# A change to a kernel

A Trainium2 kernel in Tile. Each change is traced through the code before it is run; then its result is given, and at the end why.

## The inputs

From the reference program:

~~~python
D_MODEL = 2048
BATCH = 1
SEQ = 512
DEPTH = 1
CHUNK = 64
Q_BLOCK = 128
HEAD_DIM = 64
N_HEADS_DIFF = D_MODEL // (4 * HEAD_DIM)
N_HEADS_SB = D_MODEL // (4 * HEAD_DIM)
N_HEADS_CH = D_MODEL // (4 * HEAD_DIM)
DIFF_WIDTH = N_HEADS_DIFF * 2 * HEAD_DIM
SB_WIDTH = N_HEADS_SB * HEAD_DIM
CH_WIDTH = N_HEADS_CH * HEAD_DIM
MIX_WIDTH = DIFF_WIDTH + SB_WIDTH + CH_WIDTH
QKV_WIDTH = 3 * MIX_WIDTH
LEFT_CHUNKS = 8
BAND = (LEFT_CHUNKS + 1) * CHUNK
MAX_REL = 128
N_REL = (CHUNK - 1) + MAX_REL + 1
D_FF = 5632
CONV_WIDTH = 3
NORM_EPS = 1e-6
SUBLN_EPS = 1e-5
kernel_name = 'hybrid_chunk_causal_diff_sb_band_encoder'
_drawn_inputs = setup_inputs
def setup_inputs(seed: int = 0) -> dict:
    key = jax.random.key(seed)
    ks = jax.random.split(key, 20)
    def nrm(k, shape, scale):
        return jax.random.normal(k, shape, jnp.float32) * scale
    def gain(k, shape):
        return 1.0 + nrm(k, shape, 0.05)
    return {
        'x': nrm(ks[0], (BATCH, SEQ, D_MODEL), 1.0),
        'attn_norm': gain(ks[1], (DEPTH, D_MODEL)),
        'w_qkv': nrm(ks[2], (DEPTH, D_MODEL, QKV_WIDTH), D_MODEL ** -0.5),
        'lambda_q1': nrm(ks[3], (DEPTH, HEAD_DIM), 0.1),
        'lambda_k1': nrm(ks[4], (DEPTH, HEAD_DIM), 0.1),
        'lambda_q2': nrm(ks[5], (DEPTH, HEAD_DIM), 0.1),
        'lambda_k2': nrm(ks[6], (DEPTH, HEAD_DIM), 0.1),
        'diff_subln': gain(ks[7], (DEPTH, 2 * HEAD_DIM)),
        'sb_norm': gain(ks[8], (DEPTH, N_HEADS_SB, HEAD_DIM)),
        'rel_bias': nrm(ks[9], (DEPTH, N_HEADS_CH, N_REL), 0.2),
        'ch_norm': gain(ks[10], (DEPTH, N_HEADS_CH, HEAD_DIM)),
        'w_o': nrm(ks[11], (DEPTH, MIX_WIDTH, D_MODEL), MIX_WIDTH ** -0.5),
        'ffn_norm': gain(ks[12], (DEPTH, D_MODEL)),
        'w_gate': nrm(ks[13], (DEPTH, D_MODEL, D_FF), D_MODEL ** -0.5),
        'w_up': nrm(ks[14], (DEPTH, D_MODEL, D_FF), D_MODEL ** -0.5),
        'conv_w': nrm(ks[15], (DEPTH, CONV_WIDTH, D_FF), CONV_WIDTH ** -0.5),
        'conv_b': nrm(ks[16], (DEPTH, D_FF), 0.02),
        'w_down': nrm(ks[17], (DEPTH, D_FF, D_MODEL), D_FF ** -0.5),
        'final_norm': gain(ks[18], (D_MODEL,)),
    }
def setup_inputs(seed=0):
    import zlib
    import numpy as np
    out = dict(_drawn_inputs(seed))
    spreads = {}
    factors = {'lambda_q1': 4.379,
     'lambda_k1': 3.175,
     'lambda_q2': 64.0,
     'sb_norm': 2.939,
     'ch_norm': 2.73,
     'conv_b': 6.856,
     'diff_subln': 4.242,
     'ffn_norm': 3.115}
    for name, (base, spread) in spreads.items():
        noise = np.random.default_rng([zlib.crc32(name.encode()), seed]).standard_normal(out[name].shape)
        drawn = base * np.exp(spread * noise) if base else spread * noise
        out[name] = jnp.asarray(drawn.astype(out[name].dtype))
    for name, factor in factors.items():
        out[name] = (out[name] * factor).astype(out[name].dtype)
    return out
~~~

## The kernel

This version passes the check below. Parts that the changes do not touch are left out, as marked.

~~~python
from contextlib import ExitStack
import concourse.bass as bass
import concourse.tile as tile
from concourse import mybir
from concourse.masks import make_identity
from concourse._compat import with_exitstack
F32 = mybir.dt.float32
F32R = mybir.dt.float32r
AF = mybir.ActivationFunctionType
ALU = mybir.AluOpType
PSUM = bass.MemoryType.PSUM
DRAM = bass.MemoryType.DRAM
P = 128
S = 512
D = 2048
KT = D // P
NB = S // P
HD = 64
NFT = 44
CH = 4
NCH = NFT // CH
NSEV = 40
NEG = -3.0e38
FAR = -(2.0**127)
SB_WAIT = 28
WARM = 22
NORM_EPS = 1e-6
SUBLN_EPS = 1e-5
LAM_INIT = 0.2
WID = [512, 384, 256, 128]
OFF = [128, 640, 1024, 0]
TRI = 1280
PAD = 128
C_AN, C_FN, C_LN, C_CB, C_CW, C_SUB, C_SB, C_CH, C_END = 0, 16, 32, 48, 92, 224, 225, 229, 233
@with_exitstack
def trunk(ctx, tc, xT, wqkv, wo, wo15, wgu, wd, par, lam4, rel, out):
    nc = tc.nc
    sync, act, dve, pool, pe = nc.sync, nc.scalar, nc.vector, nc.gpsimd, nc.tensor
    ctx.enter_context(tc.manual_schedule(engines={mybir.EngineType.PE}))
    const = ctx.enter_context(tc.tile_pool(name="const", bufs=1))
    wraw = ctx.enter_context(tc.tile_pool(name="wraw", bufs=2))
    wspl = ctx.enter_context(tc.tile_pool(name="wspl", bufs=3))
    big = ctx.enter_context(tc.tile_pool(name="big", bufs=1))
    dram = ctx.enter_context(tc.tile_pool(name="dram", bufs=1, space=DRAM))
    ps_acc = ctx.enter_context(tc.tile_pool(name="ps_acc", bufs=4, space=PSUM))
    ps_att = ctx.enter_context(tc.tile_pool(name="ps_att", bufs=4, space=PSUM))
    def split(hi, lo, src):
        a = act.copy(out=hi, in_=src)
        d = dve.tensor_tensor(out=lo, in0=src, in1=hi.bitcast(F32), op=ALU.subtract)
        return a.ins, d.ins
    def mm3(o, l, r, start, stop, on=False):
        for i, (x, y) in enumerate(((0, 1), (1, 0), (0, 0))):
            pe.matmul(o, l[x], r[y], start=start and i == 0, stop=stop and i == 2, skip_group_check=on)
    def load_unit(src, to=None):
        raw = wraw.tile([P, 2048], F32, tag="raw", name="raw")
        sync.dma_start(raw, src)
        halves = []
        for h in range(2):
            if to is None:
                wh = wspl.tile([P, 1024], F32R, tag="wh", name="wh")
                wl = wspl.tile([P, 1024], F32R, tag="wl", name="wl")
# ... lines 62 to 66 left out
    def acc_bank(name="acc"):
        return ps_acc.tile([P, S], F32, tag="acc", name=name)
    def att_bank(name="att"):
        return ps_att.tile([P, S], F32, tag="att", name=name)
    def rsqrt(dst, ssq, n, eps, tmp, key, bufs=6, tag="t2", direct=False):
        w = ssq.shape[-1]
        v, y = [tmp.tile([P, S], F32, tag=tag, name=f"{name}_{key}", bufs=bufs)[:, 0:w] for name in "vy"]
# ... lines 74 to 78 left out
        act.activation(y, y, AF.Exp, scale=-0.5)
        q = tmp.tile([P, S], F32, tag=tag, name=f"q_{key}", bufs=bufs)[:, 0:w]
        act.activation(q, y, AF.Square)
        dve.scalar_tensor_tensor(out=q, in0=q, scalar=-0.5, in1=v, op0=ALU.mult, op1=ALU.mult)
        dst = q if dst is None else dst
        dve.scalar_tensor_tensor(out=dst, in0=q, scalar=1.5, in1=y, op0=ALU.add, op1=ALU.mult)
        return dst
    epsilon = const.tile([P, 1], F32, name="epsilon")
    pool.memset(epsilon, NORM_EPS)
    pt = const.tile([P, C_END], F32, name="pt")
    act.dma_start(pt, par)
    act.preload_act_table_set("natural_log_exp_and_others")
    y_dram = dram.tile([P, KT, S], F32, name="y_dram")
    x_dram = dram.tile([P, KT, S], F32, name="x_dram")
    ab_dram = dram.tile([P, 2, NSEV, S // 2], F32, name="ab_dram")
    t_dram = dram.tile([P, 4, NSEV // 2, S // 2], F32, name="t_dram")
    a_dram = dram.tile([P, NFT - NSEV, S], F32, name="a_dram")
# ... lines 96 to 100 left out
    s_dram = {key: dram.tile([P, 2048], F32, name="s_dram%d_%d_%d" % key) for key in s_parts}
    c_dram = dram.tile([P, NB, D], F32, name="c_dram")
    b_dram = dram.tile([P, KT // 2, 4, S // 2], F32, name="b_dram")
    def feature_tiles(tag, name, dtype=F32R):
        pairs = [big.tile([P, 2, S], dtype, tag=f"{tag}{j}", name=f"{name}{j}") for j in range(KT // 2)]
        return [t[:, i, :] for t in pairs for i in range(2)]
    hh, hl = feature_tiles("bh", "hh"), feature_tiles("bl", "hl")
    rs1 = const.tile([P, S], F32, tag="rs", name="rs1")
    rs1c = const.tile([P, NB], F32, name="rs1c")
    nlam = const.tile([P, 1], F32, name="nlam")
    subg = const.tile([P, 1], F32, name="subg")
    ident = const.tile([P, P], F32, name="ident")
    ones_r = const.tile([P, P], F32R, name="ones_r")
    ones = ones_r.bitcast(F32)
    pair1 = const.tile([P, P], F32R, name="pair1")
    def part(h, k):
        return h[0][k], h[1][k]
    h1 = (hh, hl)
    def project_T(halves, h, dst, ks=range(KT), first=0, last=KT - 1):
        for k in ks:
            wh, wl = halves[k // 8]
            c = (k % 8) * P
            mm3(dst, (wh[:, c : c + P], wl[:, c : c + P]), part(h, k), k == first, k == last)
    parted = []
    def start_up(tmp, places, load_next):
        units = [[], []]
        xs = []
        def load_w(u, h, piece=0, pieces=1):
            if h == piece == 0:
                raw[0] = wraw.tile([P, 2048], F32, tag="raw", name="raw")
            if piece == 0:
                wh = wspl.tile([P, 1024], F32R, tag="wh", name="wh")
                wl = wspl.tile([P, 1024], F32R, tag="wl", name="wl")
                units[u].append((wh, wl))
            wh, wl = units[u][h]
            n = 1024 // pieces
            src, dst = slice(h * 1024 + piece * n, h * 1024 + (piece + 1) * n), slice(piece * n, (piece + 1) * n)
            sync.dma_start(raw[0][:, src], wqkv[u, :, src])
            split(wh[:, dst], wl[:, dst], raw[0][:, src])
        def split_x(j, i):
            k = 2 * j + i
            gain = pt[:, C_AN + k : C_AN + k + 1]
            act.activation(hh[k], xs[j][:, i, :], AF.Copy, scale=gain)
            parted[:] = [
                dve.scalar_tensor_tensor(
                    out=hl[k], in0=xs[j][:, i, :], scalar=gain, in1=hh[k].bitcast(F32), op0=ALU.mult, op1=ALU.subtract
                ).ins
            ]
        raw = [None]
        ssum = tmp.tile([P, S], F32, tag="t2", name="ssum")
        for j in range(KT // 2):
            pool_, tag = places[j]
            xs.append(pool_.tile([P, 2, S], F32, tag=tag, name="xin"))
            if j == 0:
                for i in range(2):
                    sync.dma_start(xs[j][:, i, :], xT[:, i, :])
                    split_x(j, i)
                    load_w(0, 0, i, 4)
                for i in (2, 3):
                    load_w(0, 0, i, 4)
            else:
                sync.dma_start(xs[j], xT[:, 2 * j : 2 * j + 2, :])
                for i in range(2):
                    split_x(j, i)
                if j % 2 == 0:
                    load_w(j // 4, j // 2 % 2)
        load_next()
        for j in range(KT // 2):
            act.activation(xs[j], xs[j], AF.Square)
            if j > 0:
                dve.tensor_tensor(out=xs[0], in0=xs[0], in1=xs[j], op=ALU.add)
        dve.tensor_tensor(out=ssum, in0=xs[0][:, 0, :], in1=xs[0][:, 1, :], op=ALU.add)
        return units, ssum
    def input_scale(tmp, ssum):
        ssq = att_bank("ssq1")
        pe.matmul(ssq, ones, ssum, start=True, stop=True)
        rsqrt(rs1, ssq, D, NORM_EPS, tmp, "n1")
    def input_scale_columns():
        tr = att_bank("tr1")
        for i in range(NB):
            pe.transpose(out=tr[:, i * P : (i + 1) * P], in_=rs1[:, i * P : (i + 1) * P], identity=ident)
        dve.tensor_copy(rs1c, tr.rearrange("p (i t) -> p i t", t=P)[:, :, 0])
    def constants(tmp, khigh):
        make_identity(nc, ident)
        pool.memset(pair1.bitcast(F32), 0.0)
        pool.memset(pair1[0:HD, 0:HD].bitcast(F32), 1.0)
        pool.memset(pair1[HD:P, HD:P].bitcast(F32), 1.0)
        pool.memset(khigh[0][HD:P].bitcast(F32), 0.0)
        pool.memset(khigh[1][0:HD].bitcast(F32), 0.0)
        dist = tmp.tile([P, S], F32, tag="bias", name="dist", bufs=2)
        pool.iota(dist.bitcast(mybir.dt.int32), pattern=[[-1, S]], base=384, channel_multiplier=1)
        with tc.issue_after(parted[0]):
            dve.tensor_copy(dist, dist.bitcast(mybir.dt.int32))
        dve.scalar_tensor_tensor(out=dist, in0=dist, scalar=-1.0, in1=dist, op0=ALU.mult, op1=ALU.min)
        dve.memset(dist[0:HD, S - HD : S], NEG)
        scr = tmp.tile([P, S], F32, tag="t2", name="scr")
        lam_in = scr[:, 0 : 4 * HD].rearrange("p (a b) -> p a b", b=HD)
        lam_t = scr[:, 4 * HD : 6 * HD].rearrange("p (a b) -> p a b", b=HD)
        lam_s = scr[:, 6 * HD : 6 * HD + 2]
        sync.dma_start(scr[:, 0 : 4 * HD], lam4.partition_broadcast(P))
        dve.tensor_tensor(out=lam_t, in0=lam_in[:, 0::2, :], in1=lam_in[:, 1::2, :], op=ALU.mult)
        dve.tensor_reduce(out=lam_s, in_=lam_t, op=ALU.add, axis=mybir.AxisListType.X)
        act.activation(lam_s, lam_s, AF.Exp)
        dve.tensor_tensor(out=nlam, in0=lam_s[:, 1:2], in1=lam_s[:, 0:1], op=ALU.subtract)
        dve.tensor_scalar(out=nlam, in0=nlam, scalar1=-LAM_INIT, scalar2=None, op0=ALU.add)
        dve.tensor_scalar(out=subg, in0=pt[:, C_SUB : C_SUB + 1], scalar1=1.0 - LAM_INIT, scalar2=None, op0=ALU.mult)
        return dist
    y1 = [None, None]
    with ExitStack() as actx:
        qk = actx.enter_context(tc.tile_pool(name="qk", bufs=2))
        vp = actx.enter_context(tc.tile_pool(name="vp", bufs=4))
        tmp = actx.enter_context(tc.tile_pool(name="tmp", bufs=6))
        f5 = actx.enter_context(tc.tile_pool(name="f5", bufs=4))
        r10 = actx.enter_context(tc.tile_pool(name="r10", bufs=2))
        sm = actx.enter_context(tc.tile_pool(name="sm", bufs=3))
        LO, HI = slice(0, HD), slice(HD, P)
        khp = actx.enter_context(tc.tile_pool(name="khp", bufs=1))
        khigh = [khp.tile([P, S], F32R, tag=f"kh{c}", name=f"kh{c}") for c in range(2)]
        def values_unit(m, s, banks, halves):
            for kk in range(8):
                k = 8 * s + kk
                wh, wl = halves[kk // 4]
                c = (kk % 4) * 256
                for i in range(NB):
                    t = slice(i * P, (i + 1) * P)
                    mm3(
                        banks[i // 2][:, (i % 2) * 256 : (i % 2) * 256 + 256],
                        (hh[k][:, t], hl[k][:, t]),
                        (wh[:, c : c + 256], wl[:, c : c + 256]),
                        k == 0 and i % 2 == 0,
                        k == KT - 1 and i % 2 == 1,
                    )
                    if i % 2:
                        yield
        def values_out(m, banks):
            vs = []
            for g in range(2):
                if m < 4:
                    v = vp.tile([P, 2, NB, P], F32R, tag="v", name="v")
                    vs.append((v[:, 0], v[:, 1]))
                else:
                    v = vp.tile([P, NB, 5 * HD], F32R, tag="v", name="vv")
                    pool.memset(v[:, :, 2 * HD : 3 * HD].bitcast(F32), 0.0)
                    vs.append(v)
            for i in range(NB):
                r = rs1c[:, i : i + 1]
                for g in range(2):
                    o = (i % 2) * 256 + g * P
                    b = banks[i // 2][:, o : o + P]
                    if m < 4:
                        parts = [(vs[g][0][:, i, :], vs[g][1][:, i, :], b)]
                    else:
                        v = vs[g][:, i, :]
                        parts = [
                            (v[:, 3 * HD : 4 * HD], v[:, 4 * HD : 5 * HD], b[:, LO]),
                            (v[:, HD : 2 * HD], v[:, 0:HD], b[:, HI]),
                        ]
                    for vh, vl, b in parts:
                        act.activation(vh, b, AF.Copy, scale=r)
                        dve.scalar_tensor_tensor(
                            out=vl, in0=b, scalar=r, in1=vh.bitcast(F32), op0=ALU.mult, op1=ALU.subtract
                        )
            return vs
        def project_head(n, nxt):
            u = HEADS_AT + 2 * n
            q_bank, k_bank = acc_bank("q"), acc_bank("k")
            for j, bank in enumerate((q_bank, k_bank)):
                halves = nxt()
                for k in range(KT):
                    project_T(halves, h1, bank, (k,))
                    yield
                f = tmp.tile([P, S], F32, tag="t2", name="f")
                scale = HD**-0.5 if j == 0 else 1.0
                dve.scalar_tensor_tensor(out=f, in0=bank, scalar=scale, in1=rs1, op0=ALU.mult, op1=ALU.mult)
                a0 = qk.tile([P, S], F32R, tag=f"a0{j}", name=f"a0{j}")
                a1 = qk.tile([P, S], F32R, tag=f"a1{j}", name=f"a1{j}")
                if j == 0:
                    act.copy(out=a0[LO], in_=f[LO])
                    act.copy(out=a1[HI], in_=f[HI])
                    h0, h1_ = a0[LO], a1[HI]
                    l0, l1 = a0[HI], a1[LO]
                    qs = (a0, a1)
                else:
                    kh = khigh
                    act.copy(out=kh[0][LO], in_=f[LO])
                    act.copy(out=kh[1][HI], in_=f[HI])
                    h0, h1_ = kh[0][LO], kh[1][HI]
                    l0, l1 = a0[LO], a1[HI]
                    act.copy(out=a0[HI], in_=h0.bitcast(F32))
                    act.copy(out=a1[LO], in_=h1_.bitcast(F32))
                    ks = (a0, a1)
                dve.tensor_tensor(out=l0, in0=f[LO], in1=h0.bitcast(F32), op=ALU.subtract)
                dve.tensor_tensor(out=l1, in0=f[HI], in1=h1_.bitcast(F32), op=ALU.subtract)
            ready[n] = (qs, ks, kh)
        def parts():
            ts = [r10.tile([P, PAD + TRI], F32R, tag=t, name=t) for t in ("rh", "rl")]
            for t in ts:
                pool.memset(t[:, 0:PAD].bitcast(F32), 0.0)
            return [t[:, PAD:] for t in ts], [t for t in ts]
        def by_key(p, j):
            return (p[:, 0 : 2 * P], 2) if j == NB - 1 else (p[:, PAD + OFF[j] : PAD + OFF[j] + WID[j]], j)
        def block_scores(qkh, c, i, bank, strict=False):
            q, k, kh = qkh
            qt, kt = slice(i * P, (i + 1) * P), slice(0, max(i + 1, 2) * P)
            pe.matmul(bank[:, kt], q[c][:, qt], k[c][:, kt], start=True, stop=False)
            pe.matmul(bank[:, kt], q[c][:, qt], kh[c][:, kt], start=False, stop=not strict)
            if strict:
                w = P if i == 0 else 2 * P
                kt = slice((i + 1) * P - w, (i + 1) * P)
                pe.matmul(bank[:, kt], far[0], far[1][:, 2 * P - w :], start=False, stop=True)
        UOFF = [0, 128, 384, 768]
        def softmax_block(qkh, c, i, bias, dst, sums, n):
# ... lines 313 to 315 left out
            mx = sm.tile([P, 1], F32, tag="mx", name="mx")
# ... lines 317 to 328 left out
        def transposed(w):
            (ph, pl), p = parts()
            for j in reversed(range(NB)):
                bank = att_bank("tr")
                for i in range(j, NB):
                    o = UOFF[i] + j * P
                    pe.transpose(out=bank[:, (i - j) * P : (i - j + 1) * P], in_=w[:, o : o + P], identity=ident)
                t = slice(OFF[j], OFF[j] + WID[j])
                split(ph[:, t], pl[:, t], bank[:, 0 : WID[j]])
                yield 1
            return p
        def values_pair(c, v, p, c_tile, o):
            bank = att_bank("pv")
            first, second = (slice(3 * HD, 5 * HD), slice(2 * HD, 4 * HD)) if c == 0 else (slice(0, P), slice(HD, 3 * HD))
            for j in range(NB):
                (ph, i), (pl, _) = by_key(p[0], j), by_key(p[1], j)
                pe.matmul(bank[:, i * P : S], v[:, j, second], pl, start=j == 0, stop=False)
                pe.matmul(bank[:, i * P : S], v[:, j, first], ph, start=False, stop=j == NB - 1)
            rows, other = ((LO, HI), (HI, LO))[c]
            act.copy(out=c_tile[rows], in_=bank[other])
            dve.tensor_tensor(out=o[rows], in0=bank[rows], in1=c_tile[rows], op=ALU.add)
        def finish(o, summer, n, eps, gain, slot):
            sq = tmp.tile([P, S], F32, tag="t2", name="osq")
            squared = act.activation(sq, o, AF.Square).ins
            sh = tmp.tile([P, S], F32R, tag="t2", name="osh")
            sl = tmp.tile([P, S], F32R, tag="t2", name="osl")
# ... lines 355 to 360 left out
            def last():
                split(y1[0][slot], y1[1][slot], o)
# ... lines 363 to 375 left out
        def o_tile():
            return tmp.tile([P, S], F32, tag="t2", name="o")
        def diff_head(h, qkh, vs):
            bias = bias_diff
            dve.tensor_scalar(out=bias, in0=bias, scalar1=0.5, scalar2=None, op0=ALU.mult)
            w = f5.tile([P, TRI], F32, tag="f5", name="w")
            for i in reversed(range(NB)):
                n = (i + 1) * P
                pr = f5.tile([P, 2, S], F32, tag="f5", name="pr")
                sums = sm.tile([P, 2], F32, tag="sums", name="sums")
                for c in range(2):
                    softmax_block(qkh, c, i, bias, pr[:, c, 0:n], sums, c)
                r = sm.tile([P, 2], F32, tag="r", name="r")
# ... lines 389 to 413 left out
        def pair_out(vs, p0, p1, gain, slot):
            v = vs()
            o, ct = o_tile(), tmp.tile([P, S], F32, tag="t2", name="ct")
            values_pair(0, v, p0, ct, o)
            yield 2
            values_pair(1, v, p1, ct, o)
            yield 1
            yield from finish(o, pair1, HD, NORM_EPS, gain, slot)
        biases, rels = [], [rel[i] for i in range(8)]
        def load_bias():
            if rels:
                biases.append(tmp.tile([P, S], F32, tag="bias", name="rbias", bufs=2))
                b, r = biases[-1], rels.pop(0)
                dve.memset(b[0:HD, S - HD : S], NEG)
                act.dma_start(b[HD:P], r[HD:P])
                act.dma_start(b[0:HD, 0 : S - HD], r[0:HD, 0 : S - HD])
        def chunk_pair(p, qkh, vs):
            ws = []
            for c in range(2):
                bias = biases.pop(0)
                w = f5.tile([P, TRI], F32, tag="f5", name="w")
                ws.append(w)
                for i in reversed(range(NB)):
                    n = (i + 1) * P
                    sums = sm.tile([P, 2], F32, tag="sums", name="sums")
                    t = w[:, UOFF[i] : UOFF[i] + n]
                    softmax_block(qkh, c, i, bias, t, sums, 0)
                    r = sm.tile([P, 2], F32, tag="r", name="r")
# ... lines 442 to 451 left out
        def stick_pair(p, qkh, vs):
            zs = []
            for c in range(2):
                z = f5.tile([P, TRI], F32, tag="f5", name="z")
# ... lines 456 to 462 left out
                l = f5.tile([P, TRI], F32, tag="f5", name="l")
# ... lines 464 to 478 left out
        TOTAL = {diff_head: 30, stick_pair: 33 + SB_WAIT, chunk_pair: 39}
        NH, HEADS_AT = 16, 16
        ready, vtiles, pending, far = {}, {}, [], []
        def far_masks():
            t = tmp.tile([P, S], F32R, tag="bias", name="far", bufs=2)
            b = tmp.tile([P, S], F32, tag="t2", name="diagonal")
# ... lines 485 to 498 left out
        def unit_order():
            yield from (HEADS_AT, HEADS_AT + 1)
            for n in range(NH):
                if n + 1 < NH:
                    yield from (HEADS_AT + 2 * n + 2, HEADS_AT + 2 * n + 3)
                if n + 2 < NH:
                    yield n + 2
        def load_last():
            raw = wraw.tile([P, 4, P], F32, tag="raw", name="wlast")
            sync.dma_start(raw, wo15)
            wh = wspl.tile([P, 4, P], F32R, tag="wh", name="whl")
            wl = wspl.tile([P, 4, P], F32R, tag="wl", name="wll")
            split(wh, wl, raw)
            return wh, wl
# ... lines 513 to 515 left out
        def load_next():
            if order:
                src = order.pop(0)
                ahead.append(load_last() if src is None else load_unit(src))
        def nxt():
            load_next()
            return ahead.pop(0)
        def head(n):
            f, i = ((diff_head, n), (stick_pair, n - 8), (chunk_pair, n - 12))[(n >= 8) + (n >= 12)]
            return f(i, ready.pop(n), lambda: vtiles[n // 2][n % 2]), TOTAL[f]
        def following(n):
            yield from project_head(n + 1, nxt)
            m, s = (n + 2) // 2, n % 2
            if s == 0:
                vbanks[:] = [acc_bank("v0"), acc_bank("v1")]
            yield from values_unit(m, s, vbanks, nxt())
            if s == 1:
                vtiles[m] = values_out(m, vbanks)
        def weave(n, others, count, lead=0, slack=0, last=True):
            att, total = head(n)
            done, emitted = 0, lead
            for _ in range(lead):
                next(others)
            for w in att:
                done += w
                while emitted < count and (emitted - lead) * (total + slack) < done * (count - lead):
                    emitted += 1
                    next(others, None)
            for _ in others if last else ():
                pass
        def load_y(k, n):
            yi = wraw.tile([P, 4, S], F32, tag="raw", name="yi")
            sync.dma_start(yi[:, 0:n, :], y_dram[:, k : k + n, :])
            for i in range(n):
                split(y1[0][k + i], y1[1][k + i], yi[:, i, :])
        def first_outputs():
# ... lines 552 to 557 left out
            for _ in last:
                pass
            for u in range(4):
                halves = nxt()
                if u < 2:
                    wo_banks.extend([acc_bank("wo"), acc_bank("wo")])
                for k4 in range(8 * (u // 2), 8 * (u // 2) + 8, 4):
                    if u == 0:
                        load_y(k4 + 4, 4)
                    if u == 1 and k4 == 4:
                        load_y(12, 2)
                        pending.pop(0)()
                    for h in range(2):
                        for k in range(k4, min(k4 + 4, KT - 1)):
                            project_T([halves[h]] * 2, y1, wo_banks[u % 2 * 2 + h], (k,))
                            yield
        wo_banks = []
        vbanks = [acc_bank("v0"), acc_bank("v1")]
        pool.memset(ones, 1.0)
        idle = att_bank("idle")
        for _ in range(WARM):
            pe.matmul(idle[:, 0:P], ones_r, ones_r, start=True, stop=True)
        E = mybir.EngineType
        with tc.manual_schedule(engines={E.PE, E.DVE, E.Activation}):
            v_first, ssum1 = start_up(tmp, [(f5, "f5")] * 4 + [(r10, "rh"), (r10, "rl")] * 2, load_next)
        for s in range(2):
            for _ in values_unit(0, s, vbanks, v_first[s]):
                pass
        first = project_head(0, nxt)
        for _ in range(KT):
            next(first)
        bias_diff = constants(tmp, khigh)
        input_scale(tmp, ssum1)
        for _ in first:
            pass
        input_scale_columns()
        vtiles[0] = values_out(0, vbanks)
        for n in range(NH - 2):
            if n == 7:
# ... lines 597 to 600 left out
        last = first_outputs()
        weave(NH - 2, last, 46, last=False)
        weave(NH - 1, last, 46, 2, 14)
        pending.pop(0)()
        whl, wll = nxt()
        for m in range(4):
            mm3(wo_banks[m], (whl[:, m, :], wll[:, m, :]), part(y1, KT - 1), False, True)
    rs2 = const.tile([P, S], F32, tag="rs", name="rs2")
    h2p = ctx.enter_context(tc.tile_pool(name="h2p", bufs=1))
    ssum2 = h2p.tile([P, S], F32, tag="ssum", name="ssum2")
    h2 = []
    for n in "hl":
        pairs = [h2p.tile([P, 2, S], F32R, tag=f"h2{n}{j}", name=f"h2{n}{j}") for j in range(KT // 2)]
        h2.append([t[:, i, :] for t in pairs for i in range(2)])
    with ExitStack() as actx:
        st = actx.enter_context(tc.tile_pool(name="st2", bufs=3))
        def residual(m, bank):
            xr = st.tile([P, S], F32, tag="xr", name="xr")
# ... lines 619 to 621 left out
            xg = st.tile([P, S], F32, tag="t2", name="xg2")
# ... lines 623 to 626 left out
            sq = st.tile([P, S], F32, tag="t2", name="sq2")
# ... lines 628 to 639 left out
    with ExitStack() as actx:
        r4 = actx.enter_context(tc.tile_pool(name="r4", bufs=5))
        fp = actx.enter_context(tc.tile_pool(name="fp", bufs=2))
        gp = actx.enter_context(tc.tile_pool(name="gp", bufs=2))
        HS = S // 2
        def convolved(f, g):
            cv = fp.tile([P, S], F32, tag="cv", name="cv", bufs=1)
# ... lines 647 to 664 left out
        def new_g():
            g = gp.tile([P, 2 + 2 * S], F32, tag="g", name="g")
            pool.memset(g[:, 0:2], 0.0)
            return g, g[:, 2 + S : 2 + 2 * S]
        def store(f, u):
            if f < NSEV:
                pool.dma_start(ab_dram[:, :, f, :], u.rearrange("p (a b) -> p a b", b=HS))
            else:
                pool.dma_start(a_dram[:, f - NSEV, :], u)
        def tile_before(f):
            ts = [second[f % 2 * 2 + t][0].bitcast(F32)[:, 3, :] for t in range(2)]
            for t in range(2):
                sync.dma_start(ts[t], ab_dram[:, t, f - 4, :])
            return ts
        def token_sums(f, b11, b12, u, t12, t34):
            b21, b22 = u[:, 0:HS], u[:, HS:S]
            t1, t2, t3, t4 = t12[:, 0:HS], t12[:, HS:S], t34[:, 0:HS], t34[:, HS:S]
            dve.tensor_tensor(out=t1, in0=b11, in1=b12, op=ALU.subtract)
            dve.tensor_tensor(out=t3, in0=b22, in1=b12, op=ALU.subtract)
            for dst, x, y in ((t2, b22, t1), (t4, t2, b21)):
                dve.scalar_tensor_tensor(out=dst, in0=x, scalar=-1.0, in1=y, op0=ALU.mult, op1=ALU.subtract)
            for n, t in ((0, t12), (2, t34)):
                pool.dma_start(t_dram[:, n : n + 2, f // 8 * 4 + f % 4, :], t.rearrange("p (a b) -> p a b", b=HS))
# ... lines 688 to 702 left out
        def parts_of(pool_, tag, j, src, n):
            p = [pool_.tile([P, 4, HS], F32R, tag=f"{tag}{x}{j}", name=f"{tag}{x}{j}") for x in "hl"]
            split(p[0][:, 0:n, :], p[1][:, 0:n, :], src[:, 0:n, :])
            return p
        def sums(j):
            xt = r4.tile([P, 2, S], F32, tag="r", name="xt")
            b = r4.tile([P, 4, HS], F32, tag="r", name="b")
            t = r4.tile([P, 4, HS], F32, tag="r", name="t")
# ... lines 711 to 727 left out
        def blocks(j):
            b = r4.tile([P, 3, HS], F32, tag="r", name="b")
            sync.dma_start(b, b_dram[:, j, 1:4, :])
            return parts_of(h2p, "h2", j, b, 3)
        def strassen(f, first=False, last=False):
            half = slice(0, 1024), slice(1024, 2048)
            g, u = new_g()
            def block(name):
                return r4.tile([P, 1024], F32, tag="r", name=name)
            a21 = block("a21") if first else None
            a11 = block("a11")
            z = wraw.tile([P, 2, 1024], F32, tag="raw", name="z")
# ... lines 740 to 747 left out
            def later():
                a12, a22 = block("a12"), block("a22")
                sync.dma_start(a12, wgu[f, 0][:, half[1]])
                behind.append(sync.dma_start(a22, wgu[f, 1][:, half[1]]).ins)
                return a12, a22
            def halves(src):
                wh = wspl.tile([P, 1024], F32R, tag="wh", name="wh")
                wl = wspl.tile([P, 1024], F32R, tag="wl", name="wl")
                last_split[:] = split(wh, wl, src)
                return wh, wl
            def add(dst, x):
                dve.tensor_tensor(out=dst, in0=dst, in1=x, op=ALU.add)
            bank1, bank2 = acc_bank("c1"), acc_bank("c2")
            lo, hi = slice(0, HS), slice(HS, S)
            before, behind = None, []
            U = fp.tile([P, HS], F32, tag="U", name="U", bufs=2)
            X = fp.tile([P, HS], F32, tag="X", name="X", bufs=1)
            def product(w, comb, n, dst, start, stop):
                for k in range(8):
                    c = slice(k * P, (k + 1) * P)
                    h = comb[k]
                    mm3(dst, (w[0][:, c], w[1][:, c]), (h[0][:, n, :], h[1][:, n, :]), start and k == 0, stop and k == 7, True)
            def p1(start):
                product(w1, second, 0, bank1[:, lo], start, not start)
            def p6(start):
                product(w6, sums_, 1, bank1[:, hi], start, not start)
            def p57():
                product(halves(z[:, 0, :]), sums_, 0, bank2[:, lo], True, False)
                product(halves(z[:, 1, :]), sums_, 2, bank2[:, hi], False, True)
            def snap1():
                act.copy(out=U, in_=bank1[:, lo])
                dve.tensor_tensor(out=U, in0=bank1[:, hi], in1=U, op=ALU.add)
            def snap2():
                dve.tensor_tensor(out=X, in0=bank2[:, lo], in1=U, op=ALU.add)
                dve.tensor_tensor(out=u[:, hi], in0=bank2[:, hi], in1=X, op=ALU.add)
            def p2():
                product(w2, second, 1, bank1[:, lo], False, True)
                act.copy(out=g[:, 2 : 2 + HS], in_=bank1[:, lo])
            def p3(bank, alone):
                product(halves(a12), second, 2, bank[:, lo], alone, alone)
            def p4():
                product(halves(a22), sums_, 3, bank2[:, hi], False, True)
            def raw_product(w, rows, tok, dst, start):
                for k in range(8):
                    c = slice(k * P, (k + 1) * P)
                    h = part(h2, rows + k)
                    mm3(dst, (w[0][:, c], w[1][:, c]), (h[0][:, tok], h[1][:, tok]), start and k == 0, k == 7, True)
# ... lines 795 to 867 left out
        NPLAIN = 4
# ... lines 869 to 876 left out
    with ExitStack() as actx:
        rw = actx.enter_context(tc.tile_pool(name="rw", bufs=2))
        fe = actx.enter_context(tc.tile_pool(name="fe", bufs=2))
        ep = actx.enter_context(tc.tile_pool(name="ep", bufs=1))
        HS = S // 2
        with tc.issue_after(silu):
            act.preload_act_table_set("natural_log_exp_and_others")
        def pair(n, dtype=F32R, name="w"):
            pool_, tag, j = (big, "b", n) if n < 8 else (h2p, "h2", n - 8)
            return [pool_.tile([P, 1024], dtype, tag=f"{tag}{x}{j}", name=f"{name}{x}") for x in "hl"]
        def order_of(nb):
            first = (1, 6, 5, 7) if nb == 1 else (1, 5, 7, 6)
            return [(n, b) for b in range(nb) for n in first] + [(n, b) for n in (2, 3, 4) for b in range(nb)]
        PIECES = [(c, min(4, NSEV // CH - c) // 2) for c in range(0, NSEV // CH, 4)]
        early = [t for b in range(2) for t in pair(8 + b, F32, "f")]
        def features(piece, i):
            c, nb = PIECES[piece]
            n, b = order_of(nb)[i]
            src = early.pop(0) if early else fe.tile([P, 1024], F32, tag="f", name="f")
            if n <= 3:
                k = (c + 2 * b + int(n > 1)) * CH
                pool.dma_start(src, ab_dram[:, int(n == 3), k : k + CH, :].rearrange("p a b -> p (a b)"))
            else:
                k = (c // 2 + b) * CH
                t = {5: 0, 6: 1, 7: 2, 4: 3}[n]
                pool.dma_start(src, t_dram[:, t, k : k + CH, :].rearrange("p a b -> p (a b)"))
            return src
        def feature_parts(i, src):
            p = pair(10 + i if i < 6 else i - 6, name="f")
            split(*p, src)
            return p
        raws = [0]
        def next_raw(src):
            raws[0] += 1
            raw = (rw, wraw)[raws[0] % 2].tile([P, 2048], F32, tag="raw", name="raw")
            sync.dma_start(raw, src)
            return raw
        def weights(src):
            raw = next_raw(src)
            return [raw.rearrange("p (m i c) -> p m i c", m=4, i=4)[:, :, 2 * h : 2 * h + 2, :] for h in range(2)]
        def add(dst, x, y):
            dve.tensor_tensor(out=dst, in0=x, in1=y, op=ALU.add)
        class Seven:
            def __init__(self, c, nb, g, fs):
                self.c, self.g, self.fs, self.nb = c, g, fs, nb
                self.banks, self.s2 = {}, {}
                self.order = order_of(nb)
                self.nstep = 2 * len(self.order)
                self.read = dict(zip((12, 17, 18, 23, 27, 30), range(6)))
            def load(self):
                c, g = self.c, self.g
                w = {}
                for b in range(self.nb):
                    w["11", b] = weights(wd[c + 2 * b, g])
                    w["22", b], w["21", b] = [weights(s_dram[c + 2 * b, g, n]) for n in (1, 3)]
                for j, name in enumerate(("12", "x22")):
                    for b in range(self.nb):
                        w[name, b] = weights(wd[c + 2 * b + 1, g + j])
                self.w = w
# ... lines 936 to 948 left out
            def prepare_6(self, k):
                n, b = self.order[k // 2]
                h, w = k % 2, self.w
                if self.nb == 1:
                    n, h = 7 if k in (1, 2) else 0, k - 1
                if n == 7:
                    if h == 0:
                        self.s2[b] = [t.rearrange("p (m i c) -> p m i c", m=4, i=2) for t in pair(8 + b, F32, "s")]
                    add(self.s2[b][h], w["22", b][h], w["11", b][h])
            def parts(self, between):
                src = self.src
                wh = wspl.tile([P, 1024], F32R, tag="wh", name="wh")
                wl = wspl.tile([P, 1024], F32R, tag="wl", name="wl")
                hv, lv = [w.rearrange("p (i m c) -> p m i c", i=2, m=4) for w in (wh, wl)]
                act.copy(out=hv, in_=src)
                between()
                dve.tensor_tensor(out=lv, in0=src, in1=hv.bitcast(F32), op=ALU.subtract)
                self.ws = wh, wl
# ... lines 967 to 986 left out
            def put(self, e, row, t):
                col = slice((self.g + row) * S, (self.g + row + 1) * S)
                pool.dma_start(c_dram[:, 2 * t : 2 * t + 2, col], e, accum_op=ALU.add if self.c else ALU.bypass)
            def out_tile(self):
                return ep.tile([P, 2, S], F32, tag="e", name="c")
            def load_sums(self, row):
                g = self.g + row
                for t, e in reversed(list(enumerate(pair((1, 2, 3, 9)[g], F32, "c")))):
                    c_last[g, t] = e.rearrange("p (t c) -> p t c", t=2)
                    pool.dma_start(c_last[g, t], c_dram[:, 2 * t : 2 * t + 2, g * S : (g + 1) * S])
            def last_sums(self, k):
                r = self.banks
                def onto(row, t, n=None):
                    e = c_last[self.g + row, t]
                    if n is None:
                        add(e, self.U, e)
                    else:
                        for i in range(2):
                            add(e[:, i, :], r[n][i], e[:, i, :])
                if k == 2:
                    self.U = fe.tile([P, 2, S], F32, tag="f", name="U")
# ... lines 1008 to 1024 left out
            def sums(self, k):
# ... lines 1026 to 1028 left out
                if k == 0:
                    self.U = ep.tile([P, 2, S], F32, tag="u", name="U")
# ... lines 1031 to 1057 left out
        FIRST = dict(enumerate((0, 1, 2, 4, 6, 8, 9, 12, 14, 16, 19, 20, 22), 1))
        NEXT = dict(enumerate((8, 9, 13, 20, 22, 24, 26, 36, 37, 40, 44, 48, 50, 52)))
# ... lines 1060 to 1067 left out
        def load_features():
            if wanted:
                n, i = wanted.pop(0)
                loaded.append(features(n, i))
        def split_features(n, i):
            fs[n][order_of(PIECES[n][1])[i]] = feature_parts(i, loaded.pop(0))
        kept, a_last, raws_last, x2 = {}, [], {}, {}
        def split_weights(g, h):
            if h == 0:
                if g < 3:
                    kept[g] = [pair(n, name="k") for n in ((6, 7), (14, 15), (0, 8))[g]]
                else:
                    kept[g] = [[wspl.tile([P, 1024], F32R, tag=f"w{x}", name=f"w{x}") for x in "hl"] for _ in range(2)]
            split(*[w.rearrange("p (i m c) -> p m i c", i=2, m=4) for w in kept[g][h]], raws_last[g][h])
        def split_gated(h):
            a_last.append([t.rearrange("p (a b) -> p a b", b=S) for t in pair(4 + h, name="a")])
            split(*a_last[h], raws_last["a"][h])
        def load_residual(n):
            for i, t in enumerate(pair(10 + n, F32, "x")):
                g = 2 * n + i
                x2[g] = t.rearrange("p (a b) -> p a b", b=HS)
                pool.dma_start(x2[g], x_dram[:, 4 * g : 4 * g + 4, 0:HS])
        for _ in range(4):
# ... lines 1091 to 1093 left out
        E = mybir.EngineType
        with tc.manual_schedule(engines={E.PE, E.DVE, E.Activation, E.SP, E.Pool}):
# ... lines 1096 to 1100 left out
            for s in range(len(steps)):
# ... lines 1102 to 1125 left out
                if (u, k) == (last - 1, 5):
                    raws_last["a"] = [ep.tile([P, 2, S], F32, tag=tag, name="araw") for tag in "ue"]
# ... lines 1128 to 1133 left out
            PARTS = [(0, 1), (2,), (3,)]
            rs3 = const.tile([P, S], F32, tag="rs", name="rs3")
            sqs = [t for n in (12, 13) for t in pair(n, F32, "q")]
            ep_sq = h2p.tile([P, S], F32, tag="ssum", name="q3")
            xs3 = {}
            for p in (1, 2):
                xs3[p] = rw.tile([P, KT, P], F32, tag="raw", name="x3")
                pool.dma_start(xs3[p], x_dram[:, :, (p + 1) * P : (p + 2) * P])
            def load_last(g):
                raw = wraw.tile([P, 2048], F32, tag="raw", name="raw")
                sync.dma_start(raw, wd[NCH - 1, g])
                v = raw.rearrange("p (m i c) -> p m i c", m=4, i=4)
                raws_last[g] = [v[:, :, 2 * h : 2 * h + 2, :] for h in range(2)]
            def width(p):
                return len(PARTS[p]) * P
            def x_of(p, g):
                return x2[g] if p == 0 else xs3[p][:, 4 * g : 4 * g + 4, :]
            def products(p, g, halfway=None):
                for t in PARTS[p]:
                    q = slice(t * P, (t + 1) * P)
# ... lines 1154 to 1167 left out
            def sums_on(g, t, bank):
                c = c_last[g, t // 2][:, t % 2, :]
                dve.tensor_tensor(out=c, in0=bank, in1=c, op=ALU.subtract if g % 2 else ALU.add)
            def square_of(p, g):
                w = 4 * width(p)
                if g == 0:
                    return sqs[p % 2][:, 0:w]
                if p == 2:
                    return (sqs[2], sqs[3], ep_sq)[g - 1][:, 0:w]
                return sqs[2 + g % 2][:, 0:w]
            def gains(p, g):
                for m in range(4):
                    x = x_of(p, g)[:, m, :]
                    act.activation(x, x, AF.Copy, scale=pt[:, C_LN + 4 * g + m : C_LN + 4 * g + m + 1])
# ... lines 1182 to 1203 left out
            class Temporaries:
                places = [(ep, "u"), (ep, "e"), (fe, "f")]
                def tile(self, shape, dtype, tag, name, bufs):
                    pool_, tag = self.places[0]
                    self.places.append(self.places.pop(0))
                    return pool_.tile([P, 1024], dtype, tag=tag, name=name)[:, 0:S]
            def fold(p):
                w, s = width(p), square_of(p, 0)
                add(s[:, 0 : 2 * w], s[:, 0 : 2 * w], s[:, 2 * w : 4 * w])
                add(s[:, 0:w], s[:, 0:w], s[:, w : 2 * w])
            def scale_of(p):
# ... lines 1215 to 1227 left out
                v, y, q = [roots.tile([P, S], F32, None, f"{x}_n3{p}", 0)[:, 0:w] for x in "vyq"]
# ... lines 1229 to 1237 left out
            def leave(p, g, queue):
                w = width(p)
                t = slice(PARTS[p][0] * P, PARTS[p][0] * P + w)
                x = x_of(p, g)
                dve.tensor_tensor(out=x, in0=x, in1=rs3[:, t].unsqueeze(1).to_broadcast([P, 4, w]), op=ALU.mult)
                queue.dma_start(out[:, 4 * g : 4 * g + 4, t], x)
            items = [(p, g) for p in range(3) for g in range(4)]
            scales = [scale_of(p) for p in range(3)]
            def middle():
                turn(2, 2)
                next(scales[1])
# ... lines 1249 to 1284 left out
    def unit(w):
        return w.reshape(KT, P, P).transpose(1, 0, 2).reshape(P, 2048)
# ... lines 1287 to 1296 left out
    wqkv = np.stack(units)
# ... lines 1298 to 1322 left out
    xT = np.asarray(i["x"])[0].T.reshape(KT, P, S).transpose(1, 0, 2)
    return {"xT": xT, "wqkv": wqkv, "wo": wo, "wo15": wo15, "wgu": wgu, "wd": wd, "par": par, "lam4": lam4, "rel": rel}
def kernel(**inputs):
# ... lines 1326 to 1332 left out
    for name, a in _layout(inputs).items():
        a = np.ascontiguousarray(a)
        arrays[f"in_{name}"] = a
        args.append(nc.dram_tensor(f"in_{name}", a.shape, _mybir.dt.from_np(a.dtype), kind="ExternalInput").ap())
    args.append(nc.dram_tensor("out_0", (P, KT, S), F32, kind="ExternalOutput").ap())
# ... lines 1338 to 1342 left out
~~~

## The check

Each version is built for the chip and then run in the instruction-level simulator with its race detector on. The run must end, and the outputs must be finite and agree with the reference within bounds. A version can fail by a data race, a semaphore race, a deadlock, NaN or inf, wrong values, a read of memory that it has not written, or a refusal by the build. The simulator fills memory that was never written with NaN and refuses most reads of bytes that still belong to an earlier tile. Tile gives a tile its slot at its first write; tiles of one tag take their slots in the order in which the code first writes them, while other ready work may be reordered; a deadlock over slots is found when the kernel is built.

## Change 1, to the kernel above

~~~diff
--- before.py
+++ after.py
@@ -23,7 +23,7 @@
 NEG = -3.0e38
 FAR = -(2.0**127)
 SB_WAIT = 28
-WARM = 22
+WARM = 12
 NORM_EPS = 1e-6
 SUBLN_EPS = 1e-5
 LAM_INIT = 0.2
@@ -125,25 +125,25 @@
     def start_up(tmp, places, load_next):
         units = [[], []]
         xs = []
-        def load_w(u, h, piece=0, pieces=1):
-            if h == piece == 0:
+        def load_w(u, first, n):
+            if first == 0:
                 raw[0] = wraw.tile([P, 2048], F32, tag="raw", name="raw")
-            if piece == 0:
+            h, c = first // 1024, first % 1024
+            if c == 0:
                 wh = wspl.tile([P, 1024], F32R, tag="wh", name="wh")
                 wl = wspl.tile([P, 1024], F32R, tag="wl", name="wl")
                 units[u].append((wh, wl))
             wh, wl = units[u][h]
-            n = 1024 // pieces
-            src, dst = slice(h * 1024 + piece * n, h * 1024 + (piece + 1) * n), slice(piece * n, (piece + 1) * n)
-            sync.dma_start(raw[0][:, src], wqkv[u, :, src])
-            split(wh[:, dst], wl[:, dst], raw[0][:, src])
-        def split_x(j, i):
-            k = 2 * j + i
+            r = raw[0][:, first : first + n]
+            sync.dma_start(r, wqkv[u, :, first : first + n])
+            return lambda: split(wh[:, c : c + n], wl[:, c : c + n], r)
+        def split_x(k):
             gain = pt[:, C_AN + k : C_AN + k + 1]
-            act.activation(hh[k], xs[j][:, i, :], AF.Copy, scale=gain)
+            x = xs[k // 2][:, k % 2, :]
+            act.activation(hh[k], x, AF.Copy, scale=gain)
             parted[:] = [
                 dve.scalar_tensor_tensor(
-                    out=hl[k], in0=xs[j][:, i, :], scalar=gain, in1=hh[k].bitcast(F32), op0=ALU.mult, op1=ALU.subtract
+                    out=hl[k], in0=x, scalar=gain, in1=hh[k].bitcast(F32), op0=ALU.mult, op1=ALU.subtract
                 ).ins
             ]
         raw = [None]
@@ -151,19 +151,19 @@
         for j in range(KT // 2):
             pool_, tag = places[j]
             xs.append(pool_.tile([P, 2, S], F32, tag=tag, name="xin"))
-            if j == 0:
-                for i in range(2):
-                    sync.dma_start(xs[j][:, i, :], xT[:, i, :])
-                    split_x(j, i)
-                    load_w(0, 0, i, 4)
-                for i in (2, 3):
-                    load_w(0, 0, i, 4)
+            u, c = j // 4, j % 4 * 512
+            if j < 2:
+                for k in (2 * j, 2 * j + 1):
+                    sync.dma_start(xs[j][:, k % 2, :], xT[:, k, :])
+                    split_w = load_w(u, c + k % 2 * 256, 256)
+                    split_x(k)
+                    split_w()
             else:
                 sync.dma_start(xs[j], xT[:, 2 * j : 2 * j + 2, :])
-                for i in range(2):
-                    split_x(j, i)
-                if j % 2 == 0:
-                    load_w(j // 4, j // 2 % 2)
+                split_w = load_w(u, c, 512)
+                split_x(2 * j)
+                split_w()
+                split_x(2 * j + 1)
         load_next()
         for j in range(KT // 2):
             act.activation(xs[j], xs[j], AF.Square)
@@ -216,6 +216,19 @@
         LO, HI = slice(0, HD), slice(HD, P)
         khp = actx.enter_context(tc.tile_pool(name="khp", bufs=1))
         khigh = [khp.tile([P, S], F32R, tag=f"kh{c}", name=f"kh{c}") for c in range(2)]
+        def values_start(banks, halves):
+            for k in range(8):
+                w = [p[:, (k % 4) * 256 : (k % 4) * 256 + 256] for p in halves[k // 4]]
+                for n, (x, y) in enumerate(((0, 0), (1, 0), (0, 1))):
+                    for i in range(NB):
+                        o = (i % 2) * 256
+                        pe.matmul(
+                            banks[i // 2][:, o : o + 256],
+                            (hh, hl)[x][k][:, i * P : (i + 1) * P],
+                            w[y],
+                            start=k == n == 0 and i % 2 == 0,
+                            stop=False,
+                        )
         def values_unit(m, s, banks, halves):
             for kk in range(8):
                 k = 8 * s + kk
@@ -261,14 +274,10 @@
                             out=vl, in0=b, scalar=r, in1=vh.bitcast(F32), op0=ALU.mult, op1=ALU.subtract
                         )
             return vs
-        def project_head(n, nxt):
+        def project_head(n, nxt, late=None, scale=None):
             u = HEADS_AT + 2 * n
             q_bank, k_bank = acc_bank("q"), acc_bank("k")
-            for j, bank in enumerate((q_bank, k_bank)):
-                halves = nxt()
-                for k in range(KT):
-                    project_T(halves, h1, bank, (k,))
-                    yield
+            def parts_of(j, bank):
                 f = tmp.tile([P, S], F32, tag="t2", name="f")
                 scale = HD**-0.5 if j == 0 else 1.0
                 dve.scalar_tensor_tensor(out=f, in0=bank, scalar=scale, in1=rs1, op0=ALU.mult, op1=ALU.mult)
@@ -279,7 +288,6 @@
                     act.copy(out=a1[HI], in_=f[HI])
                     h0, h1_ = a0[LO], a1[HI]
                     l0, l1 = a0[HI], a1[LO]
-                    qs = (a0, a1)
                 else:
                     kh = khigh
                     act.copy(out=kh[0][LO], in_=f[LO])
@@ -288,10 +296,21 @@
                     l0, l1 = a0[LO], a1[HI]
                     act.copy(out=a0[HI], in_=h0.bitcast(F32))
                     act.copy(out=a1[LO], in_=h1_.bitcast(F32))
-                    ks = (a0, a1)
                 dve.tensor_tensor(out=l0, in0=f[LO], in1=h0.bitcast(F32), op=ALU.subtract)
                 dve.tensor_tensor(out=l1, in0=f[HI], in1=h1_.bitcast(F32), op=ALU.subtract)
-            ready[n] = (qs, ks, kh)
+                return a0, a1
+            for j, bank in enumerate((q_bank, k_bank)):
+                halves = nxt()
+                for k in range(KT):
+                    project_T(halves, h1, bank, (k,))
+                    if (j, k) == (1, late):
+                        scale()
+                        qs = parts_of(0, q_bank)
+                    yield
+                if j == 0 and late is None:
+                    qs = parts_of(0, q_bank)
+            ks = parts_of(1, k_bank)
+            ready[n] = (qs, ks, khigh)
         def parts():
             ts = [r10.tile([P, PAD + TRI], F32R, tag=t, name=t) for t in ("rh", "rl")]
             for t in ts:
@@ -575,20 +594,17 @@
         vbanks = [acc_bank("v0"), acc_bank("v1")]
         pool.memset(ones, 1.0)
         idle = att_bank("idle")
+        dve.memset(hl[KT - 1].bitcast(F32), 1.0)
         for _ in range(WARM):
-            pe.matmul(idle[:, 0:P], ones_r, ones_r, start=True, stop=True)
+            pe.matmul(idle, ones_r, hl[KT - 1], start=True, stop=True)
         E = mybir.EngineType
         with tc.manual_schedule(engines={E.PE, E.DVE, E.Activation}):
             v_first, ssum1 = start_up(tmp, [(f5, "f5")] * 4 + [(r10, "rh"), (r10, "rl")] * 2, load_next)
-        for s in range(2):
-            for _ in values_unit(0, s, vbanks, v_first[s]):
-                pass
-        first = project_head(0, nxt)
-        for _ in range(KT):
-            next(first)
+        values_start(vbanks, v_first[0])
+        for _ in values_unit(0, 1, vbanks, v_first[1]):
+            pass
         bias_diff = constants(tmp, khigh)
-        input_scale(tmp, ssum1)
-        for _ in first:
+        for _ in project_head(0, nxt, 4, lambda: input_scale(tmp, ssum1)):
             pass
         input_scale_columns()
         vtiles[0] = values_out(0, vbanks)
~~~

### Trace

1. The diff, hunk by hunk.
- `WARM` goes from 22 to 12.
- `load_w(u, first, n)` issues the DMA into `raw[0]` and returns a lambda that does the split. Tags "raw" (2 slots), "wh"/"wl" (3 slots each).
- `split_x(k)` replaces `split_x(j, i)`. It touches `xs`, `hh`, `hl`, `parted`.
- The loop over j loads weights at every j: 2x256 columns for j < 2, 512 columns after that.
- `values_start` is new. It does the first 8 k of value unit 0 into `vbanks`, with the order of the three partial products changed.
- `project_head` gains `late` and `scale`; the part-making moves into `parts_of(j, bank)`.
- The warm-up matmuls write the whole `idle` bank with `hl[KT - 1]` as moving operand, after a new `dve.memset`.
- The call order becomes `values_start`, `values_unit(0, 1, ...)`, `constants`, then `project_head(0, ...)` with `input_scale` called inside it.

2. Does the new loader cover every weight column? `u, c = j // 4, j % 4 * 512`.
- j=0: unit 0, columns 0 and 256. j=1: 512 and 768. j=2: 1024 for 512 columns. j=3: 1536 for 512.
- j=4..7 repeats this for unit 1 in 512s: 0, 512, 1024, 1536.
- Inside, `h, c = first // 1024, first % 1024`: first=1024 gives h=1, c=0, a new wh/wl pair; first=1536 gives h=1, c=512 into the same pair. No piece crosses 1024.
- Both 2048-column units are written whole, raw and split.

3. Does the returned lambda capture stale names? It closes over `wh, wl, c, n, r`, all locals of that one `load_w` call, and it runs before the next call in every branch. `raw = [None]` is bound before the loop that calls `load_w`. The views stay correct.

4. Are all `xs` tiles filled before `split_x` reads them? For j < 2, k = 0,1 and 2,3 are loaded as `xs[j][:, k % 2, :]` from `xT[:, k, :]`, each before its own `split_x(k)`. For j = 7 the whole pair is loaded, then `split_x(14)` and `split_x(15)` run. `parted` ends holding the instruction for k=15, and `constants` uses it afterwards. All 16 parts get written.

5. Can the three wspl slots lock up in the manually ordered region? The fourth wh is unit 1 half 1, first split at j=6. It needs the slot of unit 0 half 0, which the PE last reads at k=3 in `values_start`.
- That PE work needs hh/hl 0..3 and the pieces of j=0 and j=1, all earlier on Activation and DVE.
- `load_next` then adds two halves. The fifth waits for unit 0 half 1 (k=4..7; inputs ready by j=3). The sixth waits for unit 1 half 0 (k=8..11; hh up to 11 and the j=4,5 pieces, all earlier).
- The third raw tile waits only for unit 0's splits. The inner lines of `load_unit` are partly left out, but its two halves are visible.
- Every wait points to earlier work on the other engine, so no cycle forms.

6. Does the warm-up's borrowed `hl[15]` harm anything? `dve.memset(hl[KT - 1].bitcast(F32), 1.0)` fills [128, 512] before the first read; `ones` is filled by `pool.memset(ones, 1.0)`.
- Output `idle` is [128, 512] fp32, 2048 bytes, exactly one bank, and 512 is the moving maximum.
- `split_x(15)` later overwrites `hl[15]`, and Tile orders that after the warm reads and the memset.
- The PE has the warm matmuls at the head of its order. Could they stall behind DVE? The memset depends on nothing, and the DVE splits that need a PE release cannot precede it: that release needs `values_start`, which follows the warm matmuls.
- `idle` is never read. Values are unaffected.

7. Does `values_start` compute the same sum? With `w = [wh slice, wl slice]` and `(hh, hl)[x]`, the pairs (0,0), (1,0), (0,1) are hi·hi, lo·hi, hi·lo: the three terms of `mm3`, reordered. Columns `(k % 4) * 256` and `halves[k // 4]` match `values_unit`. k runs 0..7, then `values_unit(0, 1, ...)` runs `k = 8 * s + kk` = 8..15. Nothing is missed or doubled.

8. Are the accumulation flags sound? `start=k == n == 0 and i % 2 == 0` is true for i=0 (bank 0) and i=2 (bank 1), once each.
- By the Trainium skill's PSUM page, `first_mm` clears the bits of the whole 2 KiB bank over the quadrants written, and a later matmul without it overwrites where the bit is clear.
- So i=1 at k=n=0 comes directly after i=0, finds columns 256..511 clear and overwrites. From n=1 on, all four regions accumulate.
- No second start reaches these banks; in `values_unit`, `k == 0` is false for s=1. `stop` comes at k=15 with i odd, the same closing flag as before the change.
- The i=0 half has no stop of its own, which was so before the change too, in a version that passes the check.
- The sum is right.

9. In `project_head`, does the local name `scale` shadow the parameter? `scale = HD**-0.5 ...` is inside `parts_of`, thus its own local. `scale()` is called in the outer body, where it is the lambda. `h1` stays the outer pair, since `parts_of` assigns only `h1_`.

10. Is `qs` always bound? For head 0, `(j, k) == (1, 4)` occurs once and sets it; the `late is None` branch is skipped. For the other heads `(1, None)` never matches, and `parts_of(0, q_bank)` runs after j=0's last yield, where the old code made the parts. `ks` follows, and `ready[n]` takes `khigh`, the same object as the old `kh`.

11. Head 0 with `late=4`: are reads of `q_bank` and `rs1` defined? `q_bank` closes at j=0, k=15. At (1,4) `input_scale` issues the ssq matmul into its own att bank, `rsqrt` writes `rs1`, then `parts_of(0)` reads both. `k_bank`'s open group lies in another bank, so the `start` of ssq does not clear its bits.

12. Can the PE block at ssq? It needs `ssum`, made by Activation and DVE at the end of `start_up` after the `load_next` splits. Those wait on PE value work through k=11, all ahead of ssq. During j=1 the newest unit's second half waits for unit 17's half 0 (k 0..7 of the same loop). ssq depends on none of those splits, so PE passes.

13. Tag "t2", six slots: `ssum`, `scr`, then v, y, q, then f for q: six. The seventh, f for k, needs a free slot, and that of `ssum` is free after ssq. The order of first writes is unchanged from before. The hidden lines of `rsqrt` do not alter the order of calls.

14. Moved `constants`: `khigh` zeros, `ident` and `pair1` are still written before their first use, since `act.copy` into `khigh` and the transposes in `input_scale_columns` come later. Its inputs `pt`, `parted` and `lam4` are ready. The acc banks are still v0, v1, q, k: four of four.

15. Weighing: no step left a fault. The riskiest new access is the half-bank accumulation in `values_start`; `start=k == n == 0 and i % 2 == 0` closes it. Second is the borrowed `hl[15]`, ordered by its memset and the later `split_x(15)`. The forecast is that the version passes.

Verdict before the run: it passes the check (chance of passing: 91 in 100).

### Result

The version passed the check.

## Why change 1 passed

A near version read memory that it had not written, or went out of bounds:

~~~text
RuntimeError: Attempt to read data for sbuf tensor rs1_125 (id: 24) accessed memory that's uninitialized
~~~

From that version to this one:

~~~diff
--- before.py
+++ after.py
@@ -275,12 +275,8 @@
                         )
             return vs
-        def project_head(n, nxt):
+        def project_head(n, nxt, late=None, scale=None):
             u = HEADS_AT + 2 * n
             q_bank, k_bank = acc_bank("q"), acc_bank("k")
-            for j, bank in enumerate((q_bank, k_bank)):
-                halves = nxt()
-                for k in range(KT):
-                    project_T(halves, h1, bank, (k,))
-                    yield
+            def parts_of(j, bank):
                 f = tmp.tile([P, S], F32, tag="t2", name="f")
                 scale = HD**-0.5 if j == 0 else 1.0
@@ -293,5 +289,4 @@
                     h0, h1_ = a0[LO], a1[HI]
                     l0, l1 = a0[HI], a1[LO]
-                    qs = (a0, a1)
                 else:
                     kh = khigh
@@ -302,8 +297,19 @@
                     act.copy(out=a0[HI], in_=h0.bitcast(F32))
                     act.copy(out=a1[LO], in_=h1_.bitcast(F32))
-                    ks = (a0, a1)
                 dve.tensor_tensor(out=l0, in0=f[LO], in1=h0.bitcast(F32), op=ALU.subtract)
                 dve.tensor_tensor(out=l1, in0=f[HI], in1=h1_.bitcast(F32), op=ALU.subtract)
-            ready[n] = (qs, ks, kh)
+                return a0, a1
+            for j, bank in enumerate((q_bank, k_bank)):
+                halves = nxt()
+                for k in range(KT):
+                    project_T(halves, h1, bank, (k,))
+                    if (j, k) == (1, late):
+                        scale()
+                        qs = parts_of(0, q_bank)
+                    yield
+                if j == 0 and late is None:
+                    qs = parts_of(0, q_bank)
+            ks = parts_of(1, k_bank)
+            ready[n] = (qs, ks, khigh)
         def parts():
             ts = [r10.tile([P, PAD + TRI], F32R, tag=t, name=t) for t in ("rh", "rl")]
@@ -598,10 +604,6 @@
         for _ in values_unit(0, 1, vbanks, v_first[1]):
             pass
-        first = project_head(0, nxt)
-        for _ in range(KT + 4):
-            next(first)
         bias_diff = constants(tmp, khigh)
-        input_scale(tmp, ssum1)
-        for _ in first:
+        for _ in project_head(0, nxt, 4, lambda: input_scale(tmp, ssum1)):
             pass
         input_scale_columns()
~~~

The easiest place to break is `rs1`. Head 0 makes its query parts with `dve.scalar_tensor_tensor(out=f, in0=bank, scalar=scale, in1=rs1, ...)`, while `rs1` is written only by `rsqrt` inside `input_scale`. Program order must put the writer first.

The near version called `next(first)` `KT + 4`, that is 20, times. The old generator yields 16 times for j = 0, so the 17th call resumes past k = 15 and runs the part-making code. That reads `rs1` before `input_scale(tmp, ssum1)` has been traced, and the message names `rs1_125` as uninitialized memory.

The kernel before the change called it only `KT` = 16 times. It stopped at the k = 15 yield, and `input_scale` came before the remaining steps.

Here `parts_of` is a separate function, and at (1, 4) the code runs `scale()` and then `qs = parts_of(0, q_bank)`. The `late is None` guard skips the earlier call for head 0. So five k of the key projection (0 to 4, into `k_bank`) go ahead of the scale, yet the first read of `rs1` follows its write. The deciding rule, that a read traced before any write finds unwritten memory, comes from the message and the check.

The trace in hindsight. The forecast was right. Step 11 decided it: at (1,4) `input_scale` writes `rs1`, "then `parts_of(0)` reads both"; step 10 adds that the `late is None` branch is skipped for head 0. Steps 5 and 13 lean on partly hidden lines of `load_unit` and `rsqrt`; the pass shows that no slot deadlock was found there when the kernel was built. It also settles the borrowed `hl[15]` and the reordered accumulation for the simulator; a chip was not run.

To carry over. When a generator is advanced further before the code that produces a value it reads, count its yields and see which statements the extra `next` runs. Code after the last yield of an inner loop runs on the following call.
